# A change to a kernel

A Trainium2 kernel in raw Bass. Each change is traced through the code before it is run; then its result is given, and at the end why.

## The inputs

From the reference program:

~~~python
D_MODEL = 1024
BATCH = 1
SEQ = 1024
DEPTH = 2
GRID_W = 64
N_HEADS = 16
HEAD_DIM = D_MODEL // N_HEADS
NA_ROWS = 8
NA_COLS = 16
NA_QCOLS = NA_COLS
NA_KCOLS = 2 * NA_COLS
GQA_KV_HEADS = 4
GQA_GROUP = N_HEADS // GQA_KV_HEADS
Q_BLOCK = 128
ROPE_THETA = 10000.0
ROPE_PAIRS = HEAD_DIM // 4
N_GROUPS = 4
EXPERTS_PER_GROUP = 8
N_EXPERTS = N_GROUPS * EXPERTS_PER_GROUP
TOP_K = 2
D_EXPERT = D_MODEL // 2
MOE_BLOCK = 128
N_MIXERS = 2
N_NA_LAYERS = (DEPTH + 1) // 2
N_GQA_LAYERS = DEPTH // 2
DEEPNORM_ALPHA = (2 * DEPTH) ** 0.25
DEEPNORM_BETA = (8 * DEPTH) ** -0.25
ADA_INIT = 0.2
LN_EPS = 1e-5
RMS_EPS = 1e-6
DEPTH_2 = 1
CHUNK = 64
MLA_WIDTH = D_MODEL // 2
MLA_V_DIM = 64
MLA_HEADS = MLA_WIDTH // MLA_V_DIM
MLA_QK_NOPE = 64
MLA_QK_ROPE = 32
MLA_Q_RANK = D_MODEL // 4
MLA_KV_RANK = D_MODEL // 8
GDN_WIDTH = D_MODEL // 4
GDN_HEAD_DIM = 64
GDN_HEADS = GDN_WIDTH // GDN_HEAD_DIM
GDN_CONV = 4
POOL_WIDTH = D_MODEL - MLA_WIDTH - GDN_WIDTH
POOL_GROUPS = 4
def setup_inputs(seed=0):
    out = dict(first_inputs(seed))
    for name, value in second_inputs(seed + 1).items():
        if name != "x":
            out[name + "_2"] = value
    return out
def setup_inputs(seed=0):
    import zlib
    import numpy as np
    out = dict(_drawn_inputs(seed))
    spreads = {}
    factors = {'ada_b': 3.514,
     'na_rpb': 5.571,
     'gqa_q_norm': 8.0,
     'gqa_k_norm': 8.0,
     'moe_b_group': 5.332,
     'moe_b_expert': 4.68,
     'mla_q_norm_2': 8.0,
     'mla_kv_norm_2': 7.638,
     'gdn_a_log_2': 3.067,
     'gdn_out_norm_2': 19.689,
     'pool_scale_2': 10.57,
     'router_b_group_2': 28.07,
     'router_b_expert_2': 6.434}
    for name, (base, spread) in spreads.items():
        noise = np.random.default_rng([zlib.crc32(name.encode()), seed]).standard_normal(out[name].shape)
        drawn = base * np.exp(spread * noise) if base else spread * noise
        out[name] = __import__('jax').numpy.asarray(drawn.astype(out[name].dtype))
    for name, factor in factors.items():
        out[name] = (out[name] * factor).astype(out[name].dtype)
    return out
~~~

## The kernel

This version passes the check below. Parts that the changes do not touch are left out, as marked.

~~~python
import math
from contextlib import ExitStack
import numpy as np
import concourse.bass as bass
from concourse import mybir
P = 128
F32 = mybir.dt.float32
I32 = mybir.dt.int32
U32 = mybir.dt.uint32
ALU = mybir.AluOpType
ACT = mybir.ActivationFunctionType
AX = mybir.AxisListType
ds = bass.ds
S = 1024
D = 1024
TILES = S // P
GRID_W = 64
HEAD = 64
# ... lines 19 to 40 left out
    def sem(self, name):
        self.sems.append(self.nc.alloc_semaphore(f"{self.name}_{name}"))
        return self.sems[-1]
    def credit(self, pool, sems, source):
        spare = self.sb("spare", [1, 16])
        for sem in sems:
# ... lines 47 to 75 left out
def pair_attention(nc, name, qT, kT, v, oT, ident, ahead, *, heads, kv_heads):
    PAIRS, SHARE = heads // 2, heads // kv_heads
    UNITS, HALF = PAIRS * TILES, S // 2
    natural = oT.rearrange("p j (r g c) -> p j g r c", g=TILES, c=GRID_W // TILES)
    with Stage(nc, name) as st:
# ... lines 81 to 100 left out
        with st.block() as block:
# ... lines 102 to 107 left out
            def _(pe):
                def score(n):
                    j, t = n // TILES, n % TILES
                    for c in range(2):
                        for h in range(2):
                            half = slice(h * HEAD, (h + 1) * HEAD)
                            if c == 0 and n:
                                pe.wait_ge(p_ready, 2 * (n - 1) + h + 1)
                            last = pe.matmul(scores[h][:, c * HALF:(c + 1) * HALF], qT[half, j, t * P:(t + 1) * P],
                                             kT[half, 2 * j // SHARE, c * HALF:(c + 1) * HALF], start=True, stop=True)
# ... lines 118 to 156 left out
            def _(dve):
                def row_max(n):
                    dve.wait_ge(s_half, n + 1)
                    dve.tensor_reduce(parts[:, n % 2, 0:1], scores[0][:, 0:HALF], AX.X, ALU.max).then_inc(part_max, 1)
                    dve.wait_ge(s_ready, 2 * n + 1)
                    dve.tensor_reduce(parts[:, n % 2, 1:2], scores[0][:, HALF:], AX.X, ALU.max).then_inc(part_max, 1)
# ... lines 163 to 212 left out
def front(nc, name, a, w, mods, table, spread_table, keep, qT, kT, v, w_room):
    KC, CW, QW, RING, BANKS, LEAD = D // P, 512, 2048, 4, 4, 2
    QUARTERS = len(mods) * (6 * D // QW)
    STEPS, ITEMS = KC * (QUARTERS - 1), 48
    H, R, C = a["na_rpb"].shape[1:]
# ... lines 218 to 220 left out
    with Stage(nc, name) as st:
# ... lines 222 to 245 left out
        def quarter_of(q):
            weights, bias, which, dst = mods[q // 3]
            cols = slice(q % 3 * QW, (q % 3 + 1) * QW)
# ... lines 249 to 253 left out
        with st.block() as block:
# ... lines 255 to 310 left out
            def _(pe):
# ... lines 312 to 327 left out
                def by_channels(k, items):
                    pe.wait_ge(w0_in[k], 16)
                    pe.wait_ge(h_ready, k + 1)
                    for n in items:
# ... lines 332 to 378 left out
            def evacuate_item(eng, n, copy, scaled):
# ... lines 380 to 388 left out
                (scaled if c < 2 else copy)(dst, acc[n % BANKS][:, :]).then_inc(mm_cp[n % 2], 1)
# ... lines 390 to 403 left out
            def _(dve):
# ... lines 405 to 423 left out
                for k in range(KC):
                    pair = slice(2 * k, 2 * k + 2)
# ... lines 426 to 449 left out
def neighbour_pairs(nc, name, a, spread_table, qT, kT, v, flat, ident, raw, w_out, ahead, bias_room):
    H, PAIRS = 16, 8
    UNITS = PAIRS * TILES
    HALO = 3 * P
    with Stage(nc, name) as st:
# ... lines 455 to 480 left out
        with st.block() as block:
# ... lines 482 to 515 left out
            def _(pe):
                def score(n):
# ... lines 518 to 521 left out
                    for h in range(2):
                        half = slice(h * HEAD, (h + 1) * HEAD)
# ... lines 524 to 606 left out
            def _(act):
                copy = lambda o, i: act.activation(o, i, ACT.Copy)
                def exponentials(n):
                    cols = slice(0, keys(n)[1] * P)
# ... lines 611 to 630 left out
def last_norm(nc, name, x, given, alpha, x_out, pairs, gates, ident, x_room):
    HALF, DEEP = D // 2, 4
    with Stage(nc, name) as st:
# ... lines 634 to 642 left out
        scaled, y_done, z_done, summed, mean_done, warmed = (
            st.sem(n) for n in ("scaled", "y_done", "z_done", "summed", "mean_done", "warmed"))
        squared, eps_added, inv_done, root_done, centred, o_done = (
            st.sem(n) for n in ("squared", "eps_added", "inv_done", "root_done", "centred", "o_done"))
        with st.block() as block:
# ... lines 648 to 664 left out
            def _(pe):
                pe.wait_ge(scaled, 1)
                for t in range(TILES):
# ... lines 668 to 670 left out
                    for n in range(2):
                        for k, src in enumerate((first, second)):
                            last = pe.matmul(y[t % DEEP][:, n * HALF:(n + 1) * HALF], each[:, k, t], src[:, t, n * HALF:(n + 1) * HALF],
# ... lines 674 to 699 left out
            def _(dve):
# ... lines 701 to 715 left out
                def normed(t):
# ... lines 717 to 723 left out
                dve.tensor_tensor(each[:, :, :, :].rearrange("p k t q -> p (k t) q"), ident[:, :].unsqueeze(1).to_broadcast([P, 2 * TILES, P]),
                                  gates[:, :, :].rearrange("p k t -> p (k t)").unsqueeze(2).to_broadcast([P, 2 * TILES, P]), ALU.mult).then_inc(scaled, 1)
                for t in range(TILES + 2):
# ... lines 727 to 732 left out
                    if t >= 2:
                        normed(t - 2)
def norm_qkv(nc, name, x, given, alpha, x_out, pairs, gates, w, q_gain, k_gain, a, qT, kT, v, scale):
    KC, HALF, TURN, HQ, HK = D // P, D // 2, 2, 16, 4
    NH = HQ + HK
    W, QKW = w.shape[1], NH * HEAD
    GROUPS = W // 512
    FILLS = 5
    out_rows = x_out.rearrange("(r g c) n -> g r c n", g=TILES, c=GRID_W // TILES)
    with Stage(nc, name) as st:
        ident = a["kept_ident"]
        wt = st.sb("wt", [P, KC, W])
# ... lines 745 to 763 left out
        heads = lambda u: u.rearrange("p (h w) -> p h w", w=HEAD)
# ... lines 765 to 772 left out
        with st.block() as block:
# ... lines 774 to 841 left out
            def _(act):
# ... lines 843 to 854 left out
                def spread_qk(t):
                    cols = slice(t * P, (t + 1) * P)
# ... lines 857 to 923 left out
            def _(dve):
                step, shaped, turning = steps(dve, nv, 0), steps(dve, sd, 0), steps(dve, rv, 0)
                def combine(t):
# ... lines 927 to 931 left out
                    step(dve.bn_stats(bn[:, j, 0], z[:, j, 0:HALF]))
                    step(dve.bn_stats(bn[:, j, 1], z[:, j, HALF:]))
# ... lines 934 to 956 left out
                def rope(t):
                    u = qk[:, t % 2]
                    dve.wait_ge(squared, t + 1)
                    turning(dve.tensor_reduce(ms[:, :], heads(sq[:, :]), AX.X, ALU.add))
# ... lines 961 to 967 left out
                    for m, (h0, h1) in enumerate(parts):
                        last = dve.tensor_tensor(heads(u)[:, h0:h1], heads(u)[:, h0:h1], cos[:, m, t].unsqueeze(1).to_broadcast([P, h1 - h0, HEAD]), ALU.mult)
# ... lines 970 to 974 left out
                    dve.tensor_tensor(heads(out[:, 0:D]), heads(u)[:, 0:HQ], rn[:, 0:HQ].unsqueeze(2).to_broadcast([P, HQ, HEAD]), ALU.mult).then_inc(rope_done, 1)
                    for f in range(2):
                        last = dve.tensor_tensor(out[:, D:].rearrange("p (h f w) -> p h f w", f=2, w=HEAD)[:, :, f], heads(u)[:, HQ:],
                                                 rn[:, HQ:].unsqueeze(2).to_broadcast([P, HK, HEAD]), ALU.mult)
                    last.then_inc(rope_done, 1)
                def rope_last(m):
# ... lines 981 to 984 left out
                    last_step(dve.tensor_reduce(ms[:, h0:h1], heads(sq[:, h0 * HEAD:h1 * HEAD]), AX.X, ALU.add))
# ... lines 986 to 990 left out
                    last_step(dve.tensor_tensor(heads(u), heads(u), cos[:, m, LAST].unsqueeze(1).to_broadcast([P, h1 - h0, HEAD]), ALU.mult))
                    last_step(dve.tensor_tensor(u, u, turned_u, ALU.add))
                    dve.wait_ge(last_roots, m + 1)
                    if m == 0:
                        dve.wait_ge(turned, fills["qk", LAST - 1, 2] + 1)
                        dve.tensor_tensor(heads(out[:, 0:D]), heads(u), rn[:, 0:HQ].unsqueeze(2).to_broadcast([P, HQ, HEAD]), ALU.mult).then_inc(rope_done, 1)
                    else:
                        for f in range(2):
                            last = dve.tensor_tensor(out[:, D:].rearrange("p (h f w) -> p h f w", f=2, w=HEAD)[:, :, f], heads(u),
# ... lines 1000 to 1011 left out
def norm_mix(nc, name, x, given, alpha, x_out, pairs, gates, room, w, q_gain, kv_gain, w_uq, w_ukv, a, padded, qT, kT, v, scale, z_room):
    KC, HALF, TURN, MH, DK = D // P, D // 2, 2, 8, 96
    RQ, RKV, RR = 256, 128, 32
    LAT = RQ + RKV + RR
    W = w.shape[1]
    COLS = ((0, LAT), (LAT, LAT + 512), (LAT + 512, LAT + 1024), (LAT + 1024, W))
    GROUPS, UPS = len(COLS), 5
    proj = padded[GDN_TAPS - 1:, :]
    with Stage(nc, name) as st:
        ident = a["kept_ident"]
        wt = st.sb("wt", [P, KC, W])
# ... lines 1023 to 1031 left out
        pr, lat, latn, latT = st.sb("pr", [P, W - LAT]), spare.take([P, LAT]), st.sb("latn", [P, RQ + RKV + DK]), st.sb("latT", [P, 3, P])
# ... lines 1033 to 1053 left out
        with st.block() as block:
# ... lines 1055 to 1083 left out
            def _(pool):
                pool.memset(zero[:, :], 0.0).then_inc(zeroed, 1)
                pool.memset(latn[:, :], 0.0).then_inc(blank, 1)
                def spread_rope(t):
                    cols = slice(t * P, (t + 1) * P)
# ... lines 1089 to 1172 left out
            def _(act):
# ... lines 1174 to 1200 left out
                def spread_latents(t):
                    f = fills["lat", t, 0]
                    cols = slice(t * P, (t + 1) * P)
# ... lines 1204 to 1220 left out
                def keep_raised(t):
                    cols = slice(t * P, (t + 1) * P)
# ... lines 1223 to 1266 left out
            def _(dve):
                step, shaped, latent, turning = steps(dve, nv, 0), steps(dve, sd, 0), steps(dve, lv, 0), steps(dve, qv, 0)
                def combine(t):
# ... lines 1270 to 1274 left out
                    step(dve.bn_stats(bn[:, j, 0], z[:, j, 0:HALF]))
                    step(dve.bn_stats(bn[:, j, 1], z[:, j, HALF:]))
# ... lines 1277 to 1325 left out
def latent_attention(nc, name, qT, kT, v_dram, ident, ahead, *, heads, dk, taps, shifted, probs_room, held, keys):
    PAIRS = heads // 2
    UNITS = PAIRS * TILES
    TURN = 3
# ... lines 1330 to 1334 left out
    with Stage(nc, name) as st:
        v = st.sb("v", [P, TILES, heads * HEAD])
# ... lines 1337 to 1353 left out
        pre, mag, rel, lnp, gg, eb, beta, gc, kdf = (held["gates"][n] for n in GDN_GATES)
# ... lines 1355 to 1367 left out
        with st.block() as block:
# ... lines 1369 to 1452 left out
            def _(dve):
# ... lines 1454 to 1474 left out
                def gate_rates():
# ... lines 1476 to 1480 left out
                    setup(dve.reciprocal(beta[:, :, :], eb[:, :, :]))
# ... lines 1482 to 1484 left out
                def gate_decays():
                    dve.wait_ge(gate_p, 2)
                    setup(dve.tensor_tensor(flat(kdf), lasts, flat(gc), ALU.subtract))
# ... lines 1488 to 1554 left out
def out_norm(nc, name, weight_of, wr, given, x, alpha, x_out, h_out, keep, srcT, early, room, place=lambda k: k, x_room=None, z_room=None, x_tiles=TILES, side_room=None):
    KC, HALF, TURN = D // P, D // 2, 3
    R = wr.shape[2]
    gate, g, b, shift, scale = given
    with Stage(nc, name) as st:
# ... lines 1560 to 1571 left out
        SIDE = [slice(0, R), slice(P // 2, P // 2 + R)]
# ... lines 1573 to 1585 left out
        with st.block() as block:
# ... lines 1587 to 1609 left out
            def _(pe):
# ... lines 1611 to 1632 left out
                for t in range(TILES):
# ... lines 1634 to 1636 left out
                    for c, k in by_half if t == LAST else sorted(by_half, key=lambda v: v[1]):
                        last = pe.matmul(acc[t % 2][:, c * HALF:(c + 1) * HALF], srcT[:, place(k), t * P:(t + 1) * P],
                                         weight_of(k)[:, c * HALF:(c + 1) * HALF], start=k == 0, stop=k == KC - 1)
# ... lines 1640 to 1686 left out
            def _(dve):
# ... lines 1688 to 1700 left out
                def counted(t, c):
                    step(dve.bn_stats(bn[:, t % 2, c], z[:, t % 2, c * HALF:(c + 1) * HALF]))
                for t in range(TILES):
                    j = t % 2
                    if t == LAST:
                        if t in x_in:
                            dve.wait_ge(x_in[t], 16)
                        for c in range(2):
                            cols = slice(c * HALF, (c + 1) * HALF)
# ... lines 1710 to 1717 left out
                    else:
                        dve.wait_ge(mm_done, t + 1)
                        gated(t, slice(0, D))
# ... lines 1721 to 1723 left out
                        added(t, slice(0, D))
# ... lines 1725 to 1785 left out
        free, uses, before = [-1] * slots, [0] * slots, [None] * slots
# ... lines 1787 to 1797 left out
def mixture(nc, name, keep, bt, constants, h, wg, wu, wd, pairs, layer, row_table, gate_row, ahead, layout):
    F = wg.shape[-1]
    KC, FC = D // P, F // P
# ... lines 1801 to 1810 left out
    pins = slice(PINS[0], PINS[1] + 1, PINS[1] - PINS[0])
# ... lines 1812 to 1814 left out
    DEEP = 4 if layout.joint else 3
    ident, cst, raw, tok_id = (keep[n] for n in ("ident", "cst", "raw", "tok_id"))
    with Stage(nc, name) as st:
# ... lines 1818 to 1875 left out
        half = [slice(0, 4), slice(4, 8)]
# ... lines 1877 to 1886 left out
        def pieces(n):
            parts = layout.blocks[n][1]
            size = min(P if width == P else width & -width for _, _, width in parts)
            return [(r, slice(row + s, row + s + size)) for r, row, width in parts for s in range(0, width, size)]
# ... lines 1891 to 1899 left out
        def cols(e):
            return slice(e * 512, (e + 1) * 512)
        at = {}
        with st.block() as block:
# ... lines 1904 to 2185 left out
            def _(pe):
# ... lines 2187 to 2199 left out
                def list_pins():
                    for i in range(PINNED):
                        pe.wait_ge(d, at[f"pin{i}"])
                    for t in range(T):
                        for i in range(PINNED):
                            part = slice(i * HALF_P, (i + 1) * HALF_P)
# ... lines 2206 to 2399 left out
GDN_H = 4
GDN_W = GDN_H * HEAD
GDN_TAPS = 4
GDN_GATES = ("pre", "mag", "rel", "lnp", "gg", "eb", "beta", "gc", "kdf")
GDN_HELD = {"early": [11776], "z": [TILES, GDN_W], "square": [6, P], "small": [8, 64], "ab": [TILES, 2 * GDN_H], "al": [GDN_H], "dtb": [GDN_H], "og": [64]}
def gdn_loads(held, padded, first, first_ab, first_z, conv_w, a_log, dt_bias, out_gain, a):
    W, H = GDN_W, GDN_H
    early = held["early"]
    loads = [(held["ab"][:, :, :], rows(padded[GDN_TAPS - 1:, first_ab:first_ab + 2 * H])), (held["al"][:, :], a_log.partition_broadcast(P)),
             (held["dtb"][:, :], dt_bias.partition_broadcast(P)), (held["square"][:, :, :], a["gdn_square"]), (held["small"][:, :, :], a["gdn_small"]),
             (held["og"][:, :], out_gain.partition_broadcast(P)), (held["z"][:, :, :], rows(padded[GDN_TAPS - 1:, first_z:first_z + W]))]
    for s in range(GDN_TAPS):
        loads.append((early[:, 6144 + s * 3 * W:6144 + (s + 1) * 3 * W], conv_w[s].partition_broadcast(P)))
        for t in range(2):
            at = (t * GDN_TAPS + s) * 3 * W
            loads.append((early[:, at:at + 3 * W], padded[t * P + s:(t + 1) * P + s, first:first + 3 * W]))
# ... lines 2416 to 2420 left out
def gdn_views(held, flat):
    W = GDN_W
    early = held["early"]
    xt = early[:, 0:2 * GDN_TAPS * 3 * W].rearrange("p (j s n) -> p j s n", j=2, s=GDN_TAPS)
    cw = early[:, 6144:6144 + GDN_TAPS * 3 * W].rearrange("p (s n) -> p s n", s=GDN_TAPS)
    acc = early[:, 9216:9216 + 6 * W].rearrange("p (j n) -> p j n", j=2)
    homes = [flat[:, t * 3 * W:(t + 1) * 3 * W] for t in range(5)] + [acc[:, 0], acc[:, 1], xt[:, 1, 0]]
    return xt, cw, homes
def gdn(nc, name, padded, first, a, mixT, room, flat_room, held, past_keys, keys, dec, pooled, w_pool, ahead, kq_room):
    H, W = GDN_H, GDN_W
    G, STEPS = len(POOL_WINDOWS), TILES // 2
    HALF = TILES // 2
    LEVELS = 6
    N = 2 * TILES
    C = 64
    with Stage(nc, name) as st:
# ... lines 2437 to 2439 left out
        sq = early[:, 10752:10752 + 4 * W].rearrange("p (j n) -> p j n", j=2)
# ... lines 2441 to 2445 left out
        qkv = mid[:, :].rearrange("p (t n) -> p t n", t=TILES)
        X, XT, tt = (mid[:, n * 2048:(n + 1) * 2048].rearrange("p (n w) -> p n w", w=C) for n in range(3))
        osq = mid[:, 0:2048].rearrange("p (t n) -> p t n", t=TILES)
        KQT = keys[:, 0:4096].rearrange("p (n w) -> p n w", w=2 * C)
        kT = keys[:, 4096:6144].rearrange("p (n w) -> p n w", w=P)
        e = [keys[:, n * 2048:(n + 1) * 2048].rearrange("p (n w) -> p n w", w=C) for n in range(2)]
        glI = keys[:, 4096:6144].rearrange("p (n h w) -> p n h w", n=N, h=2)
        kb = sb("kb", [P, TILES, W])
        res = kb
        qd = sb("qd", [P, TILES, W])
        VR, KQ = Room(flat_room).take([P, TILES * H, 2 * C]), kq_room.rearrange("p (n w) -> p n w", w=2 * C)
        dec, at = dec.rearrange("p (n w) -> p n w", w=C), past_keys[:, 6:8, :].rearrange("p h (n w) -> p (h n) w", w=C)
        diag = at
        CUM, LAST, SAME, MINUS, LAST0 = range(5)
        past = past_keys[:, :, :].rearrange("p h s -> p (h s)")
        pp = past[:, 2048:4096].rearrange("p (t n) -> p t n", t=TILES)
        band = past[:, 4096:5632].rearrange("p (d g s) -> p d g s", d=3, g=G)
        pw = past[:, 5632:5632 + G // 2 * C].rearrange("p (a n) -> p a n", n=C)
        psc = past[:, 5760:5760 + G // 2]
        pdT = past[:, 6144:7168].rearrange("p (j n) -> p j n", j=2)
        ident = a["kept_ident"]
        ident2, upper, masks = small[:, 0], small[:, 1], small[:, 2:]
        beta, gc, kdf = (held["gates"][n] for n in ("beta", "gc", "kdf"))
        eg, nbe = (sb(n, [P, TILES, H]) for n in ("eg", "nbe"))
        glx = early[:, 6144:6144 + 2 * TILES * H].rearrange("p (c n) -> p c n", c=2)
        spot = lambda n, size: room[:, :, :].rearrange("p t n -> p (t n)")[:, n * TILES * H:(n + size) * TILES * H].rearrange("p (t h) -> p t h", t=TILES)
        ms, inv, rn = (spot(2 * n, 2) for n in range(3))
        ms2, inv2, rn2 = (spot(n, 1) for n in range(6, 9))
        ps = st.ps("ps", [P, 8, 512])
# ... lines 2475 to 2480 stand in the diff
            pair(n) for n in ("e_ready", "t_done", "tt_ready", "x_done", "xt_done", "x_ready", "xt_ready"))
        uw_done, uw_v, uw_a, mq_done, mt_ready, qt_ready = (pair(n) for n in ("uw_done", "uw_v", "uw_a", "mq_done", "mt_ready", "qt_ready"))
        s_done, s_ready = pair("s_done"), pair("s_ready")
        kq_slot, mq_slot, b_done, within_done, qs_slot, inner_ready, o_ready = (
            st.sem(n) for n in ("kq_slot", "mq_slot", "b_done", "within_done", "qs_slot", "inner_ready", "o_ready"))
        res_turned = [st.sem(f"res_turned{f}") for f in range(2)]
        pool_in, ahead_in, pd_done, pd_cp, pm_done, pm_scaled = (
            st.sem(n) for n in ("pool_in", "ahead_in", "pd_done", "pd_cp", "pm_done", "pm_scaled"))
        o_done, o_sq, o_sum, o_inv, o_rn, o_scaled, out_ready = (
            st.sem(n) for n in ("o_done", "o_sq", "o_sum", "o_inv", "o_rn", "o_scaled", "out_ready"))
        flat = lambda v: v.rearrange("p t h -> p (t h)")
        wide = lambda v, n=C: v.unsqueeze(2).to_broadcast([P, v.shape[1], n])
        each = lambda v, n: v.unsqueeze(1).to_broadcast([P, n, C])
        heads = lambda v: v.rearrange("p t (h w) -> p t h w", w=C)
        per_head = lambda v, f: v[:, HALF * f:HALF * (f + 1)].unsqueeze(3).to_broadcast([P, HALF, H, C])
        items = lambda f: slice(16 * f, 16 * f + 16)
        by_head = lambda v: v.rearrange("p (t h) w -> p t h w", h=H)
        half = lambda c: slice(c * C, (c + 1) * C)
        def banks(b, n, w):
            return ps[:, b:b + n].rearrange("p b s -> p (b s)").rearrange("p (n w) -> p n w", w=w)
        T_BANK, X_BANK = (0, 2), (4, 6)
        TURN_BANK = {"k": ((0, 3), (6, 7)), "q": ((2, 5), (0, 3)), "kb": ((1, 4), (2, 1))}
        KQ_BANK = (4, 0)
        out_tiles = (0, 1, 4, 5), (2, 3, 6, 7)
        mix_part = lambda f, g: mixT[:, 2 * f + 1].rearrange("p (b a n) -> p b a n", b=2, a=2)[:, :, g]
        turned_bank = lambda f, g: 4 + g + 2 * f
        with st.block() as block:
            @block.sync
            def _(sp):
# ... lines 2510 to 2524 left out
                    sp.dma_start(dst, src).then_inc(ahead_in, 16)
                sp.wait_ge(ahead_in, 16 * (len(after_uw) + len(after_mt) + len(after_mq)))
            @block.vector
            def _(dve):
                setup = steps(dve, su_v, 0)
                def negative_keys():
                    dve.wait_ge(su_a, 3)
                    setup(dve.scalar_tensor_tensor(nbe[:, :, :], eg[:, :, :], -1.0, beta[:, :, :], ALU.mult, ALU.mult))
                def last_decay(c):
                    dve.wait_ge(su_a, 3)
                    for hp in range(2):
                        part = glx[half(hp), c].rearrange("p (t g h) -> p t g h", t=TILES, g=2)[:, :, :, hp]
                        for g in range(2):
                            dve.tensor_tensor(glI[half(hp), c:N:2, g], small[half(hp), 0].unsqueeze(1).to_broadcast([C, TILES, C]),
                                              part[:, :, g].unsqueeze(2).to_broadcast([C, TILES, C]), ALU.mult).then_inc(gl_ready, 1)
                def sums(t):
                    if t:
                        dve.wait_ge(squared, t)
                    dve.tensor_reduce(ms[:, t], sq[:, t % 2].rearrange("p (h w) -> p h w", w=C), AX.X, ALU.add).then_inc(summed, 1)
                def normalise(f):
                    t = slice(HALF * f, HALF * f + HALF)
                    dve.wait_ge(summed, HALF * (f + 1))
                    dve.tensor_scalar(ms[:, t], ms[:, t], RMS_EPS, None, ALU.add).then_inc(inv_ready, 1)
                    dve.wait_ge(inv_ready, 2 * f + 1)
                    dve.reciprocal(inv[:, t], ms[:, t]).then_inc(inv_ready, 1)
                def norm_keys(f):
                    t = slice(HALF * f, HALF * f + HALF)
                    v = heads(qkv[:, t, 0:2 * W])
                    dve.wait_ge(rn_ready, 2 * f + 2)
# ... lines 2554 to 2571 stand in the diff
                        dve.wait_ge(dec_ready, 4)
                    dve.wait_ge(atqk_done, f + 1)
                    dve.tensor_tensor(at[:, it], banks(KQ_BANK[f], 4, P)[:, :, 0:C], dec[:, it], ALU.mult).then_inc(at_ready, 1)
                    dve.tensor_tensor(KQ[:, it, C:2 * C], banks(KQ_BANK[f], 4, P)[:, :, C:2 * C], dec[:, it], ALU.mult).then_inc(qk_ready, 1)
                def level_input(lv, f):
                    it = items(f)
                    dve.tensor_tensor(e[lv % 2][:, it], at[:, it], each(masks[:, lv], 16), ALU.mult).then_inc(e_ready[f], 1)
                for t in range(TILES):
                    sums(t)
                    if t % HALF == HALF - 1:
# ... lines 2582 to 2592 stand in the diff
                    level_input(0, f)
                for lv in range(LEVELS):
                    for f in range(2):
# ... lines 2596 to 2601 stand in the diff
                        else:
                            if lv < LEVELS - 1:
                                dve.wait_ge(x_done[f], lv)
                                dve.tensor_tensor(X[:, it], X[:, it], banks(X_BANK[f], 2, C), ALU.subtract).then_inc(x_ready[f], 1)
                            dve.wait_ge(xt_done[f], lv)
                            dve.tensor_tensor(XT[:, it], XT[:, it], banks(T_BANK[f], 2, C), ALU.subtract).then_inc(xt_ready[f], 1)
                        if lv + 1 < LEVELS:
                            level_input(lv + 1, f)
                    if 1 <= lv <= 2:
                        last_decay(lv - 1)
                for f in range(2):
                    dve.wait_ge(uw_done[f], 1)
                    for b in range(2):
                        n = 4 * f + b
                        dve.tensor_copy(UW[:, 4 * n:4 * n + 4].rearrange("p n w -> p (n w)"), ps[:, n]).then_inc(uw_v[f], 1)
                dve.wait_ge(gl_ready, 8)
                for f in range(2):
                    dve.wait_ge(mq_done[f], 1)
                    for m in range(2):
                        if m:
                            dve.wait_ge(qt_ready[f], 1)
                        b = 4 * f + 2 * m
                        dve.tensor_tensor(MT[:, 4 * b:4 * b + 8], banks(b, 2, P)[:, :, 0:C],
                                          glI[:, 2 * b:2 * b + 4].rearrange("p n h w -> p (n h) w"), ALU.add).then_inc(mt_ready[f], 1)
                for n in range(N - 1):
                    dve.wait_ge(s_done[0], n + 1)
                    dve.tensor_copy(states[:, n + 1, 0], ps[:, n % 2, 0:C]).then_inc(s_ready[0], 1)
                for g in range(2):
                    o = ps[:, 4 + g:8:2].rearrange("p b (n w) -> p b n w", w=C)
# ... lines 2631 to 2657 left out
            def _(act):
                setup = steps(act, su_a, 0)
                def spread_decays():
                    setup(act.activation(eg[:, :, :], gc[:, :, :], ACT.Exp))
                    setup(act.activation(kdf[:, :, :], kdf[:, :, :], ACT.Exp))
# ... lines 2663 to 2666 left out
                        act.wait_ge(su_p, 2 + b)
                        act.activation(dec[:, 8 * b:8 * b + 8], banks(4 + b, 1, C), ACT.Exp).then_inc(dec_ready, 1)
                def roots(f):
                    t = slice(HALF * f, HALF * f + HALF)
                    act.wait_ge(inv_ready, 2 * f + 2)
                    act.activation(rn[:, t, 0:H], inv[:, t, 0:H], ACT.Sqrt, scale=1.0 / C).then_inc(rn_ready, 1)
                    act.activation(rn[:, t, H:2 * H], inv[:, t, H:2 * H], ACT.Sqrt).then_inc(rn_ready, 1)
                def copy_turns(f):
                    fills = [(kind, m) for kind in ("k", "q", "kb") for m in range(2)]
                    for i, (kind, m) in enumerate(fills):
                        k0, bank = 8 * f + 4 * m, TURN_BANK[kind][f][m]
                        act.wait_ge(turned, 6 * f + i + 1)
                        if kind == "k":
                            act.activation(kT[:, k0:k0 + 4].rearrange("p n w -> p (n w)"), ps[:, bank], ACT.Copy).then_inc(turns_copied, 1)
                        else:
                            part = slice(C, 2 * C) if kind == "q" else slice(0, C)
                            act.activation(KQT[:, 2 * k0:2 * k0 + 8, part], banks(bank, 1, C), ACT.Copy).then_inc(turns_copied, 1)
                def silu(t):
                    act.activation(qkv[:, t], homes[t], ACT.Silu).then_inc(silu_done, 1)
                    act.wait_ge(silu_done, t)
                    if t >= 2:
                        act.wait_ge(summed, t - 1)
                    act.activation(sq[:, t % 2], qkv[:, t, 0:2 * W], ACT.Square).then_inc(squared, 1)
                for t in range(1, TILES):
                    silu(t)
                roots(0)
                roots(1)
                spread_decays()
                decays()
                copy_turns(0)
# ... lines 2697 to 2702 stand in the diff
                        act.activation(tt[:, items(f)], banks(T_BANK[f], 2, C), ACT.Copy).then_inc(tt_ready[f], 1)
                for f in range(2):
                    act.wait_ge(uw_done[f], 1)
                    for b in range(2, 4):
                        n = 4 * f + b
                        act.activation(UW[:, 4 * n:4 * n + 4].rearrange("p n w -> p (n w)"), ps[:, n], ACT.Copy).then_inc(uw_a[f], 1)
                for f in range(2):
                    act.wait_ge(mq_done[f], 1)
                    for m in (1, 0):
                        if m == 0:
                            act.wait_ge(mt_ready[f], 1)
                        b = 4 * f + 2 * m
                        act.activation(QT[:, 4 * b:4 * b + 8], banks(b, 2, P)[:, :, C:2 * C], ACT.Copy).then_inc(qt_ready[f], 1)
                for n in range(N - 1):
                    act.wait_ge(s_done[1], n + 1)
                    act.activation(states[:, n + 1, 1], ps[:, 2 + n % 2, 0:C], ACT.Copy).then_inc(s_ready[1], 1)
                    if n % 4 == 3 or n == N - 2:
                        b = n // 4
                        act.wait_ge(within_done, 8 * (b + 1))
                        act.activation(res[:, 2 * b:2 * b + 2].rearrange("p t n -> p (t n)"), ps[:, 4 + b], ACT.Copy).then_inc(inner_ready, 1)
                def out_squares(g):
                    act.wait_ge(o_ready, 3 + 2 * g)
                    parts = lambda v: v.rearrange("p (b a t) n -> p b a (t n)", b=2, a=2)[:, :, g]
                    act.activation(parts(osq), parts(res), ACT.Square).then_inc(o_sq, 1)
                def out_roots(g):
                    group = lambda v: v.rearrange("p (b a t) h -> p b a (t h)", b=2, a=2)[:, :, g]
                    act.wait_ge(o_sum, 3 * g + 3)
                    act.activation(group(rn2), group(inv2), ACT.Sqrt).then_inc(o_rn, 1)
                def copy_means(u):
                    act.wait_ge(pd_done, u + 1)
                    if u >= 2:
                        act.wait_ge(pm_done, u - 1)
                    act.activation(pdT[:, u % 2], ps[:, u % 2], ACT.Copy).then_inc(pd_cp, 1)
                def scale_pooled(u):
                    act.wait_ge(pm_done, u + 1)
                    for j in range(G // 2):
                        last = act.activation(mixT[:, 5 + 2 * j, 2 * u * P:(2 * u + 2) * P], ps[:, 2 + u % 2, 2 * P * j:2 * P * (j + 1)],
                                              ACT.Copy, scale=psc[:, j:j + 1])
                    last.then_inc(pm_scaled, 1)
                out_squares(0)
                act.wait_ge(pool_in, 16 * 5)
                copy_means(0)
                copy_means(1)
                out_roots(0)
                scale_pooled(0)
                copy_means(2)
                scale_pooled(1)
                out_squares(1)
                copy_means(3)
                out_roots(1)
                scale_pooled(2)
                scale_pooled(3)
                for g in range(2):
                    act.wait_ge(res_turned[1], g + 1)
# ... lines 2757 to 2762 stand in the diff
                                   each(og[:, :], TILES * H), ALU.mult).then_inc(z_ready, 1)
            @block.tensor
            def _(pe):
                for c in range(2):
                    last = pe.matmul(ps[:, 2, c * TILES * H:(c + 1) * TILES * H], square[:, LAST0 + c], flat(gc[:, :, :]), start=True, stop=True)
                last.then_inc(su_p, 1)
                for b in range(4):
                    it = slice(8 * b, 8 * b + 8)
                    pe.matmul(ps[:, 4 + b], square[:, SAME], diag[:, it].rearrange("p n w -> p (n w)"), start=True, stop=False)
                    pe.matmul(ps[:, 4 + b], square[:, MINUS], wide(flat(gc[:, :, :])[:, it]), start=False, stop=False)
                    pe.matmul(ps[:, 4 + b], ident[:, :], each(upper, 8), start=False, stop=True).then_inc(su_p, 1)
                def turn(f):
                    pe.wait_ge(normed, f + 1)
                    if f:
                        pe.wait_ge(dec_ready, 4)
                    else:
                        pe.wait_ge(su_a, 3)
                    for kind, src in (("k", qkv[:, :, W:2 * W]), ("q", qkv[:, :, 0:W]), ("kb", kb[:, :, :])):
                        if kind == "q" and f == 0:
                            pe.wait_ge(dec_ready, 2)
                        if kind == "kb":
                            pe.wait_ge(kb_ready, f + 1)
                        for m in range(2):
                            if f and kind != "k":
                                pe.wait_ge(turns_copied, {"q": 1, "kb": 3}[kind] + (2 * m if kind == "kb" else m))
                            for i in range(4):
                                t, g = HALF * f + 2 * m + i // 2, i % 2
                                last = pe.transpose(ps[:, TURN_BANK[kind][f][m], i * P:(i + 1) * P], src[:, t, g * P:(g + 1) * P], ident[:, :])
                            last.then_inc(turned, 1)
                def scores(f):
                    pe.wait_ge(turns_copied, 12 if f else 8)
                    for slot in range(4):
                        if slot >= 2:
                            pe.wait_ge(kq_slot, 4 * f + slot - 1)
                        for g in range(2):
                            for c in range(2):
                                for hp in range(2):
                                    b = (slot + 2 * hp) % 4
                                    n = (HALF * f + b) * 2 + g
                                    h = 2 * g + hp
                                    last = pe.matmul(ps[half(c), KQ_BANK[f] + b, h * P:(h + 1) * P], kT[half(hp), n, half(c)], KQT[half(hp), 2 * n + c],
                                                     start=True, stop=True)
                        last.then_inc(kq_slot, 1)
                    pe.wait_ge(kq_slot, 4 * f + 4)
                    pe.sem_inc(atqk_done, 1)
                def product(f, base, left, right):
                    for i in range(16):
                        for c in range(2):
                            n = 16 * f + i
                            last = pe.matmul(ps[half(c), base + i // 8, i % 8 * C:(i % 8 + 1) * C], left[half(c), n],
                                             right[half(c)] if right is ident2 else right[half(c), n], start=True, stop=True)
                    return last
                turn(0)
                turn(1)
                scores(0)
                scores(1)
                pe.wait_ge(at_ready, 2)
                pe.wait_ge(qk_ready, 2)
                for lv in range(LEVELS):
                    for f in range(2):
                        pe.wait_ge(e_ready[f], lv + 1)
                        if lv:
                            pe.wait_ge(x_ready[f], lv)
                            pe.wait_ge(xt_ready[f], lv)
                        product(f, T_BANK[f], e[lv % 2], X if lv else ident2).then_inc(t_done[f], 1)
                    for f in range(2):
                        if lv:
                            pe.wait_ge(tt_ready[f], lv)
                            if lv < LEVELS - 1:
                                product(f, X_BANK[f], XT, tt).then_inc(x_done[f], 1)
# ... lines 2833 to 2839 stand in the diff
                            for c in range(2):
                                n = 16 * f + 4 * b + h
                                last = pe.matmul(ps[half(c), 4 * f + b, h * P:(h + 1) * P], XT[half(c), n], VR[half(c), n], start=True, stop=True)
                    last.then_inc(uw_done[f], 1)
                for f in range(2):
                    pe.wait_ge(uw_v[f], 2)
                    pe.wait_ge(uw_a[f], 2)
                    for slot in range(4):
                        if slot >= 2:
                            pe.wait_ge(mq_slot, 4 * f + slot - 1)
                        for g in range(2):
                            tiles = [(c, hp, HALF * f + (slot + 2 * c) % 4, 2 * g + hp) for hp in range(2) for c in range(2)]
                            for c, hp, t, h in tiles:
                                col = (2 * c + g) * P
                                pe.matmul(ps[half(hp), t, col:col + P], UW[half(c), 4 * t + h, C:2 * C], KQ[half(c), 4 * t + h], start=True, stop=False)
                            for c, hp, t, h in tiles:
                                col = (2 * c + g) * P
                                last = pe.matmul(ps[half(hp), t, col + C:col + P], qd[half(c), t, h * C:(h + 1) * C], ident2[half(c)],
                                                 start=False, stop=True)
                        last.then_inc(mq_slot, 1)
                    pe.wait_ge(mq_slot, 4 * f + 4)
                    pe.sem_inc(mq_done[f], 1)
                def written(n):
                    t, c = n // 2, n % 2
                    for g in range(2):
                        for hp in range(2):
                            h = 2 * g + hp
                            last = pe.matmul(ps[half(hp), 2 * g + n % 2, 0:C], KQ[half(c), 4 * t + h, 0:C], UW[half(c), 4 * t + h, 0:C],
                                             start=True, stop=n == 0)
                    last.then_inc(b_done, 1)
                inside = [(b, t2, h) for b in range(4) for t2 in range(2) for h in range(H)]
                def within(k):
                    b, t2, h = inside[k]
                    for c in range(2):
                        n = 4 * (2 * b + t2) + h
                        last = pe.matmul(ps[half(c), 4 + b, (4 * t2 + h) * C:(4 * t2 + h + 1) * C], KQ[half(c), n, C:2 * C], UW[half(c), n, 0:C],
# ... lines 2876 to 3037 left out
def stages(nc, a, out, keep):
# ... lines 3039 to 3081 left out
    with nc.sbuf_tensor("v1", [P, TILES, KVH * HEAD], F32) as v1:
        norm_qkv(nc, "n1", x1, behind, alpha, x2, shared["pairs"], keep["gates"], a["gqa_w_qkv"][0],
                 a["gqa_q_norm"][0], a["gqa_k_norm"][0], a, q1T, k1T, v1, HEAD ** -0.5)
        with nc.sbuf_tensor("o1T", [P, D // P, S], F32) as o1T:
            with nc.sbuf_tensor("w1", [P, D // P, D], F32) as w1:
                given, wr = norm_rows(lasting, R)
                pair_attention(nc, "gqa", q1T, k1T, v1, o1T, keep["ident"],
                               [(w1[:, :, :], a["gqa_w_o"][0].rearrange("(c p) n -> p c n", p=P))] +
                               norm_loads(given, wr, mod1, 2, a["ln_g"][1, 0], a["ln_b"][1, 0], mod1, 3, a["w_router"][1]), heads=16, kv_heads=KVH)
# ... lines 3091 to 3094 left out
    RQ, RKV, RR, MH, NOPE = 256, 128, 32, 8, 64
    AT_GDN = RQ + RKV + RR
# ... lines 3097 to 3104 left out
    with nc.sbuf_tensor("mixT", [P, D // P, S], F32) as mixT:
        k2 = spread[:, 0:8192].rearrange("p (h s) -> p h s", h=MH)
        if True:
# ... lines 3108 to 3110 left out
            with ExitStack() as around:
                past_values = Room(keep["flat"][:, 4096:])
                held = {n: past_values.take([P] + GDN_HELD[n]) for n in ("square", "small", "ab", "og")}
                held.update({n: around.enter_context(nc.sbuf_tensor(f"gdn_{n}", [P] + shape, F32)) for n, shape in GDN_HELD.items() if n not in held})
                held["gates"] = {n: around.enter_context(nc.sbuf_tensor(f"gdn_{n}", [P, TILES, GDN_H], F32)) for n in GDN_GATES}
                held["ea"] = around.enter_context(nc.sbuf_tensor("gdn_ea", [P, GDN_H], F32))
                latent_attention(nc, "mla", mixT, k2T, v2, keep["ident"],
                                 gdn_loads(held, padded, AT_GDN, AT_AB, AT_Z, a["gdn_conv_2"][0], a["gdn_a_log_2"][0], a["gdn_dt_bias_2"][0], a["gdn_out_norm_2"][0], a),
                                 heads=MH, dk=NOPE + RR, taps=gdn_views(held, keep["flat"]), shifted=(padded, AT_GDN), probs_room=top, held=held, keys=k2)
                keys, dec = (around.enter_context(nc.sbuf_tensor(f"gdn_{n}", [P, size], F32)) for n, size in (("keys", 6144), ("dec", 2048)))
# ... lines 3121 to 3131 left out
def kernel(**inputs):
# ... lines 3133 to 3147 left out
    for name, value in {**inputs, **host_constants()}.items():
# ... lines 3149 to 3155 left out
~~~

## The check

Each version is built for the chip and then run in the instruction-level simulator with its race detector on. The run must end, and the outputs must be finite and agree with the reference within bounds. A version can fail by a data race, a semaphore race, a deadlock, NaN or inf, wrong values, a read of memory that it has not written, or a refusal by the build. The simulator fills memory that was never written with NaN and refuses most reads of bytes that still belong to an earlier tile. The race detector takes semaphore waits and drains, with what follows from them, as order. Queue order serves between TensorE's matmuls and transposes, except in the row-tile case below; on another engine it does not order a compute instruction's write after an earlier compute instruction's read, whatever the distance. It also counts as data races, when nothing orders them, two engines on one PSUM bank and 32-partition quadrant, reads included; two matmuls from different row tiles of one tiling mode into one bank and quadrant; and two Pool instructions in which different Q7 cores both read or both write the same 16 partitions, the cores being counted from each operand's start partition. A wait on an engine's compute instruction covers its earlier compute instructions. Most reads of SBUF or PSUM bytes last written under another tensor's name are refused, padding included.

## Change 1, to the kernel above

~~~diff
--- before.py
+++ after.py
@@ -2475,6 +2475,7 @@
         su_v, su_a, su_p, dec_ready, gl_ready, z_ready = (st.sem(n) for n in ("su_v", "su_a", "su_p", "dec_ready", "gl_ready", "z_ready"))
         silu_done, squared, summed = (st.sem(n) for n in ("silu_done", "squared", "summed"))
         inv_ready, rn_ready, normed, kb_ready, scaled = (st.sem(n) for n in ("inv_ready", "rn_ready", "normed", "kb_ready", "scaled"))
+        spread_scaled = st.sem("spread_scaled")
         turned, turns_copied, atqk_done, at_ready, qk_ready = (st.sem(n) for n in ("turned", "turns_copied", "atqk_done", "at_ready", "qk_ready"))
         pair = lambda n: [st.sem(f"{n}{f}") for f in range(2)]
         e_ready, t_done, tt_ready, x_done, xt_done, x_ready, xt_ready = (
@@ -2554,18 +2555,12 @@
                     dve.tensor_tensor(v, v, rn[:, t].unsqueeze(3).to_broadcast([P, HALF, 2 * H, C]), ALU.mult).then_inc(normed, 1)
                     dve.wait_ge(normed, f + 1)
                     dve.tensor_tensor(heads(kb[:, t]), heads(qkv[:, t, W:2 * W]), per_head(beta, f), ALU.mult).then_inc(kb_ready, 1)
-                def scale_values(f):
-                    t, it = slice(HALF * f, HALF * f + HALF), items(f)
+                def scale_last_values():
+                    t, it = slice(HALF, TILES), items(1)
                     k_, v_ = (heads(qkv[:, t, n * W:(n + 1) * W]) for n in range(1, 3))
-                    dve.tensor_tensor(by_head(VR[:, it, 0:C]), v_, per_head(beta, f), ALU.mult).then_inc(scaled, 1)
-                    if f == 0:
-                        negative_keys()
-                    dve.tensor_tensor(by_head(VR[:, it, C:2 * C]), k_, per_head(nbe, f), ALU.mult).then_inc(scaled, 1)
-                def scale_rest(f):
-                    t, it = slice(HALF * f, HALF * f + HALF), items(f)
-                    q_, k_ = (heads(qkv[:, t, n * W:(n + 1) * W]) for n in range(2))
-                    dve.tensor_tensor(heads(qd[:, t]), q_, per_head(eg, f), ALU.mult).then_inc(scaled, 1)
-                    dve.tensor_tensor(by_head(KQ[:, it, 0:C]), k_, per_head(kdf, f), ALU.mult).then_inc(scaled, 1)
+                    dve.tensor_tensor(by_head(VR[:, it, 0:C]), v_, per_head(beta, 1), ALU.mult).then_inc(scaled, 1)
+                    dve.wait_ge(su_v, 1)
+                    dve.tensor_tensor(by_head(VR[:, it, C:2 * C]), k_, per_head(nbe, 1), ALU.mult).then_inc(scaled, 1)
                 def decayed(f):
                     it = items(f)
                     if f == 0:
@@ -2582,11 +2577,9 @@
                         normalise(t // HALF)
                 norm_keys(0)
                 norm_keys(1)
-                scale_values(0)
-                scale_rest(0)
-                scale_values(1)
+                negative_keys()
+                scale_last_values()
                 decayed(0)
-                scale_rest(1)
                 decayed(1)
                 dve.wait_ge(at_ready, 2)
                 for f in range(2):
@@ -2596,6 +2589,7 @@
                         it = items(f)
                         if lv == 0:
                             dve.wait_ge(e_ready[f], 1)
+                            dve.wait_ge(spread_scaled, 4 + 2 * f)
                             dve.tensor_tensor(XT[:, it], each(ident2, 16), e[0][:, it], ALU.subtract).then_inc(xt_ready[f], 1)
                             dve.wait_ge(t_done[f], 1)
                             dve.tensor_tensor(X[:, it], each(ident2, 16), banks(T_BANK[f], 2, C), ALU.subtract).then_inc(x_ready[f], 1)
@@ -2697,6 +2691,7 @@
                 copy_turns(1)
                 act.activation(z[:, :, :], z[:, :, :], ACT.Silu).then_inc(z_ready, 1)
                 act.wait_ge(z_ready, 1)
+                act.wait_ge(spread_scaled, 6)
                 for lv in range(1, LEVELS):
                     for f in range(2):
                         act.wait_ge(t_done[f], lv + 1)
@@ -2757,6 +2752,25 @@
                     act.activation(mix_part(1, g), ps[:, turned_bank(1, g)].rearrange("p (b n) -> p b n", b=2), ACT.Copy)
             @block.gpsimd
             def _(pool):
+                def scale_first_values():
+                    t, it = slice(0, HALF), items(0)
+                    pool.tensor_tensor(by_head(VR[:, it, 0:C]), heads(qkv[:, t, 2 * W:3 * W]), per_head(beta, 0), ALU.mult).then_inc(spread_scaled, 1)
+                def scale_first_keys():
+                    t, it = slice(0, HALF), items(0)
+                    pool.wait_ge(su_v, 1)
+                    pool.tensor_tensor(by_head(VR[:, it, C:2 * C]), heads(qkv[:, t, W:2 * W]), per_head(nbe, 0), ALU.mult).then_inc(spread_scaled, 1)
+                def scale_rest(f):
+                    t, it = slice(HALF * f, HALF * f + HALF), items(f)
+                    q_, k_ = (heads(qkv[:, t, n * W:(n + 1) * W]) for n in range(2))
+                    pool.tensor_tensor(heads(qd[:, t]), q_, per_head(eg, f), ALU.mult).then_inc(spread_scaled, 1)
+                    pool.tensor_tensor(by_head(KQ[:, it, 0:C]), k_, per_head(kdf, f), ALU.mult).then_inc(spread_scaled, 1)
+                pool.wait_ge(normed, 1)
+                scale_first_values()
+                pool.wait_ge(su_a, 3)
+                scale_rest(0)
+                scale_first_keys()
+                pool.wait_ge(normed, 2)
+                scale_rest(1)
                 pool.wait_ge(z_ready, 1)
                 pool.wait_ge(uw_done[0], 1)
                 pool.tensor_tensor(heads(z[:, :, :]).rearrange("p t h w -> p (t h) w"), z[:, :, :].rearrange("p t (h w) -> p (t h) w", w=C),
@@ -2833,7 +2847,8 @@
                             product(f, T_BANK[f], tt, XT).then_inc(xt_done[f], 1)
                 for f in range(2):
                     pe.wait_ge(xt_ready[f], LEVELS)
-                pe.wait_ge(scaled, 8)
+                pe.wait_ge(scaled, 2)
+                pe.wait_ge(spread_scaled, 6)
                 for f in range(2):
                     for b in range(4):
                         for h in range(H):
~~~

### Trace

1. The hunks, in order.
 - Names: one new semaphore, `spread_scaled`.
 - DVE helpers: `scale_values` and `scale_rest` go. `scale_last_values` keeps VR items 16..31, with two increments of `scaled`.
 - DVE order: `norm_keys(0)`, `norm_keys(1)`, `negative_keys()`, `scale_last_values()`, `decayed(0)`, `decayed(1)`.
 - DVE level 0: `wait_ge(spread_scaled, 4 + 2 * f)` before the XT write.
 - ACT: `wait_ge(spread_scaled, 6)` before the `tt` copies.
 - Pool: six multiplies into VR items 0..15, qd and KQ[..., 0:C], reading qkv, beta, nbe, eg and kdf.
 - PE: `scaled` 8 becomes 2, plus `spread_scaled` 6.

2. Counts. Pool increments: VR values f=0 gives 1. `scale_rest(0)` gives 2 (qd) and 3 (KQ). `scale_first_keys` gives 4. `scale_rest(1)` gives 5 and 6. The DVE increments `scaled` twice. PE's thresholds 2 and 6 equal the totals, and each counter has a single producing engine in the printed code. The waits at 4 and 6 can each be met only by the intended prefix. No semaphore race appears.

3. Coverage of the work. Before, each f had VR values, VR keys, qd and KQ: eight instructions. Now the DVE does VR values and VR keys for f=1. Pool does VR values and keys for f=0, and qd and KQ for both. That is 2 + 6 = 8. The slices agree: `items(0)` is 0..15 with tiles 0..3, and `items(1)` is 16..31 with tiles 4..7. In `scale_rest`, `range(2)` picks q at 0:256 and k at 256:512. `scale_first_values` takes 512:768, which is v. `scale_first_keys` takes 256:512, which is k, with nbe. The values match the removed forms.

4. Are the Pool inputs written before they are read? `pool.wait_ge(normed, 1)` follows the multiply of `norm_keys(0)`, which waited for `rn_ready` 2. ACT raises that in `roots(0)`, after every `silu(t)` of its queue for t = 1..7, so v of tiles 1..3 is complete. Tile 0's silu is outside this stage's printed code, and `sums(0)` reads its squares with no wait, so it belongs to earlier work. q and k of tiles 0..3 are normalised at `normed` 1. For tiles 4..7 the wait is `normed` 2.

5. eg and kdf: ACT's `spread_decays` makes eg and the in-place exponential of kdf its first two `setup` calls. Pool waits `su_a` 3 before reading either, which covers both. beta is a held gate computed in the attention stage. nbe: `negative_keys` waits `su_a` 3 and its `setup` is the DVE's first, so `su_v` 1 marks it. Pool waits `su_v` 1, and so does `scale_last_values` before its nbe read. The body of `steps` is left out, but this explicit wait, used with `su_v` starting at 0, needs only that the call increments once.

6. Do the writes into qkv's storage wait for the Pool readers? qkv covers mid words 0..6143, tile t at 768t. Tiles 0..3 are words 0..3071 and tiles 4..7 are 3072..6143. XT is words 2048..4095: f=0 writes 2048..3071, inside tiles 2..3, and needs Pool instructions 1 to 4. The wait is 4 + 0 = 4. XT for f=1 writes 3072..4095, tiles 4 and 5, read by Pool instructions 5 and 6. The wait is 4 + 2 = 6. X f=0 writes 0..1023 after the wait for 4, and X f=1 writes 1024..2047 after 6. Both lie in tiles 0..2 and are covered. A wait at 4 for f=0 is exact, because `scale_first_keys`, the last reader of tiles 0..3, is fourth.

7. tt is words 4096..6143, tiles 5..7, written by ACT from level 1. Pool's q and k reads there end at 6, and ACT waits 6. The DVE's `scale_last_values` reads v and k there too. ACT waits `t_done[f]` 2, PE waited `e_ready` for it, and the DVE incremented that after at_ready 2 on its own queue, so those reads are covered. For XT f=1 against the DVE's own reads in `scale_last_values`, queue order would not serve, but `dve.wait_ge(at_ready, 2)` waits on later DVE instructions and covers them.

8. Are the destinations free when Pool writes them earlier than the DVE did? VR occupies 4096 words of flat_room, and homes 0..4 lie in flat words 0..3839 as silu inputs. `normed` 1 implies all silus complete, as in step 4, and all DVE `sums` and both `normalise` calls precede `norm_keys(0)`. Among what may still run are `roots(1)`, which reads inv in `room`, and `norm_keys(1)`, on tiles 4..7 and kb. Neither uses VR in the printed code. KQ and qd are written after `su_a` 3, which ACT reaches after `roots(1)`. The argument lines for flat_room and kq_room at the call are left out.

9. Do the DVE and Pool collide on outputs? `decayed` writes KQ[:, it, C:2 * C], and Pool writes KQ[:, it, 0:C]: 64-word halves of each 128-word item, disjoint. VR f=1 by the DVE and f=0 by Pool are disjoint item ranges. PE reads VR only after `scaled` 2 and `spread_scaled` 6. KQ and qd are read by PE later on the same queue, and `at_ready` and `qk_ready` 2 cover the rest of KQ.

10. Is each Pool operand legal? All are SBUF and float32, so the Trainium skill's PSUM page, which denies GpSimd any PSUM access, is respected. Each starts at partition 0 over 128 partitions. Core k therefore serves the same 16 partitions in every instruction, and no two cores share a group. The six instructions do not read one another's outputs, which disposes of the warning on the GPSIMD page that consecutive Pool instructions are no barrier. The patterns have three free dimensions [4, 4, 64], some with step 0 on the last, as the DVE took them. The DVE/GpSimd shared port described on the SBUF page blocks one side and does not alter data.

11. Can it hang? Pool needs `normed` 1, `su_a` 3, `su_v` 1 and `normed` 2. `su_a` 3 comes from ACT before its new wait. The new ACT wait stands after `copy_turns(1)` and z. The DVE reaches its new wait after `decayed(1)`, having already given `normed` 2 and `su_v` 1. Pool's old wait on `z_ready` comes after its six multiplies, and ACT raises `z_ready` before waiting for 6. No cycle forms. The `decays` remainder and the sync queue (lines 2510 to 2524) are left out. No printed line other than PE's waits on gdn's `scaled`.

12. Forecast: no fault is met on the printed lines. The riskiest new access is Pool's read of qkv tiles 4..7 in `scale_rest(1)` against the XT and tt writes over the same words. `dve.wait_ge(spread_scaled, 4 + 2 * f)` and `act.wait_ge(spread_scaled, 6)` close it. The residue of doubt is the unseen room arguments and any unseen wait on `scaled`. A pass is expected.

Verdict before the run: it passes the check (chance of passing: 88 in 100).

### Result

The version passed the check. It also gave the right result on a Trainium2 chip.

## Why change 1 passed

A near version failed with a data race:

~~~text
RaceCondition: Single-core race (core 0)
WRITE(keep_ahead) without proper synchronization with prior op READ(keep_ahead) which is Pool instruction #432, but this WRITE is only synchronized with Pool instructions through #428.
Prior Instruction I-24950 :  PL TensorTensor out=[dt.float32@keep_ahead_set+8192:[[12288, 128], [128, 16], [1, 64]]] in=[dt.float32@keep_ahead_set+256:[[12288, 128], [768, 4], [1, 256]], dt.float32@gdn_kdf_set:[[32, 128], [1, 16], [0, 64]]] op=AluOpType.mult  update:S[gdn_scaled]++1
[cut]
~~~

From that version to this one (the hunks that bear on the fault; 4 others are left out):

~~~diff
--- before.py
+++ after.py
@@ -2582,4 +2590,5 @@
                         if lv == 0:
                             dve.wait_ge(e_ready[f], 1)
+                            dve.wait_ge(spread_scaled, 4 + 2 * f)
                             dve.tensor_tensor(XT[:, it], each(ident2, 16), e[0][:, it], ALU.subtract).then_inc(xt_ready[f], 1)
                             dve.wait_ge(t_done[f], 1)
@@ -2683,4 +2692,5 @@
                 act.activation(z[:, :, :], z[:, :, :], ACT.Silu).then_inc(z_ready, 1)
                 act.wait_ge(z_ready, 1)
+                act.wait_ge(spread_scaled, 6)
                 for lv in range(1, LEVELS):
                     for f in range(2):
@@ -2743,22 +2753,23 @@
             @block.gpsimd
             def _(pool):
-                def scale_values(f):
-                    t, it = slice(HALF * f, HALF * f + HALF), items(f)
-                    k_, v_ = (heads(qkv[:, t, n * W:(n + 1) * W]) for n in range(1, 3))
-                    pool.wait_ge(normed, f + 1)
-                    pool.tensor_tensor(by_head(VR[:, it, 0:C]), v_, per_head(beta, f), ALU.mult).then_inc(scaled, 1)
-                    if f == 0:
-                        pool.wait_ge(su_v, 1)
-                    pool.tensor_tensor(by_head(VR[:, it, C:2 * C]), k_, per_head(nbe, f), ALU.mult).then_inc(scaled, 1)
+                def scale_first_values():
+                    t, it = slice(0, HALF), items(0)
+                    pool.tensor_tensor(by_head(VR[:, it, 0:C]), heads(qkv[:, t, 2 * W:3 * W]), per_head(beta, 0), ALU.mult).then_inc(spread_scaled, 1)
+                def scale_first_keys():
+                    t, it = slice(0, HALF), items(0)
+                    pool.wait_ge(su_v, 1)
+                    pool.tensor_tensor(by_head(VR[:, it, C:2 * C]), heads(qkv[:, t, W:2 * W]), per_head(nbe, 0), ALU.mult).then_inc(spread_scaled, 1)
                 def scale_rest(f):
                     t, it = slice(HALF * f, HALF * f + HALF), items(f)
                     q_, k_ = (heads(qkv[:, t, n * W:(n + 1) * W]) for n in range(2))
-                    if f == 0:
-                        pool.wait_ge(su_a, 3)
-                    pool.tensor_tensor(heads(qd[:, t]), q_, per_head(eg, f), ALU.mult).then_inc(scaled, 1)
-                    pool.tensor_tensor(by_head(KQ[:, it, 0:C]), k_, per_head(kdf, f), ALU.mult).then_inc(scaled, 1)
-                for f in range(2):
-                    scale_values(f)
-                    scale_rest(f)
+                    pool.tensor_tensor(heads(qd[:, t]), q_, per_head(eg, f), ALU.mult).then_inc(spread_scaled, 1)
+                    pool.tensor_tensor(by_head(KQ[:, it, 0:C]), k_, per_head(kdf, f), ALU.mult).then_inc(spread_scaled, 1)
+                pool.wait_ge(normed, 1)
+                scale_first_values()
+                pool.wait_ge(su_a, 3)
+                scale_rest(0)
+                scale_first_keys()
+                pool.wait_ge(normed, 2)
+                scale_rest(1)
                 pool.wait_ge(z_ready, 1)
                 pool.wait_ge(uw_done[0], 1)
~~~

The riskiest place is the reuse of `mid`. `qkv`, `X`, `XT` and `tt` are views of the same words, and Pool now reads `qkv` while the DVE and ACT later overwrite it. The code settles the layout: `XT` for f=0 takes words 2048 to 3071, which are the v part of tile 2 and all of tile 3. `dve.wait_ge(spread_scaled, 4 + 2 * f)` stands before that write. At f=0 the count 4 covers `scale_first_values`, both multiplies of `scale_rest(0)` and `scale_first_keys`. At f=1 the count 6 covers all. `act.wait_ge(spread_scaled, 6)` does the same for `tt`.

The near version had neither wait. Its message names I-24950, a Pool multiply that reads `keep_ahead_set+256` with pattern `[768, 4], [1, 256]` and `gdn_kdf_set` from item 0. That is `k_` of tiles 0 to 3 in `scale_rest(0)`. The later write is not named. Likely it is the DVE's first `XT` write, which overlaps the keys of tile 3 at words 2560 to 2815; `tt` starts at 4096 and cannot meet this read. The message says that the write is synchronized with Pool only through #428, while the read is #432.

The deciding rule is the check's, borne out by the message: only waits and drains, with what follows from them, order one engine's write after another engine's read.

The trace in hindsight. The forecast was right. Steps 6 and 7 decided it: they laid `X`, `XT` and `tt` over the tiles of `qkv` and closed each overlap with the counts 4 and 6. Step 12 put the greatest risk on tiles 4..7, while the near version's message names a read of tiles 0..3; step 6 had closed that one too. Steps 5, 8 and 11 rested partly on left-out lines: the body of `steps`, the room arguments at the call, and the rest of `decays` and the sync queue. The pass settles those doubts for the simulator; the chip run gave the right result as well.

To carry over. When multiplies move to another engine and read a buffer whose words are later reused under other views, map each view's words onto the reader's tiles. Check that every overwriting engine waits for a count that includes the last reader of those words.
